# A change to a kernel

A Trainium2 kernel in Tile. Each change is traced through the code before it is run; then its result is given, and at the end why.

## The inputs

From the reference program:

~~~python
D_MODEL = 1024
BATCH = 1
SEQ = 256
DEPTH = 1
GRID_W = 64
CTX_LEN = 256
RET_HEADS = 8
RET_QK_DIM = 64
RET_V_DIM = 128
RET_QK_WIDTH = RET_HEADS * RET_QK_DIM
RET_V_WIDTH = RET_HEADS * RET_V_DIM
CHUNK = 128
ROPE_BASE = 10000.0
FOURIER_GROUPS = 4
FOURIER_GROUP_DIM = 128
FOURIER_WIDTH = FOURIER_GROUPS * FOURIER_GROUP_DIM
Q_OFF = 0
K_OFF = Q_OFF + RET_QK_WIDTH
V_OFF = K_OFF + RET_QK_WIDTH
G_OFF = V_OFF + RET_V_WIDTH
F_OFF = G_OFF + RET_V_WIDTH
IN_COLS = F_OFF + FOURIER_WIDTH
N_BRANCHES = 2
FFN_DIM = 2816
CONV_W = 3
N_MOD = 6
EPS = 1e-6
CHUNK_2 = 64
RMS_EPS = 1e-6
RW_HEADS = 8
RW_HEAD_DIM = 64
RW_WIDTH = RW_HEADS * RW_HEAD_DIM
RW_DECAY_LORA = 64
RW_AAA_LORA = 64
RW_GATE_LORA = 128
RW_GN_EPS = 64e-5
ML_HEADS = 4
ML_HEAD_DIM = 128
ML_WIDTH = ML_HEADS * ML_HEAD_DIM
ML_CONV = 4
ML_NORM_EPS = 1e-5
N_BRANCH = 2
PEER_HEADS = 8
PEER_KEYS = 128
PEER_EXPERTS = PEER_KEYS * PEER_KEYS
PEER_QDIM = 256
PEER_HALF = PEER_QDIM // 2
PEER_TOPK = 16
def setup_inputs(seed=0):
    out = dict(first_inputs(seed))
    for name, value in second_inputs(seed + 1).items():
        if name != "x":
            out[name + "_2"] = value
    return out
def setup_inputs(seed=0):
    import zlib
    import numpy as np
    out = dict(_drawn_inputs(seed))
    spreads = {}
    factors = {'b_mod': 2.731,
     'b_branch_gate': 36.556,
     'conv_b': 6.423,
     'norm1_g_2': 2.767,
     'rw_a0_2': 3.164,
     'rw_k_k_2': 64.0,
     'rw_k_a_2': 4.749,
     'rw_gn_w_2': 41.584,
     'rw_gn_b_2': 41.92,
     'ml_conv_q_b_2': 59.304,
     'ml_conv_k_b_2': 63.312,
     'ml_b_i_2': 64.0,
     'ml_norm_w_2': 39.84,
     'gate_b_2': 7.488,
     'norm2_g_2': 25.536,
     'final_g_2': 7.718}
    for name, (base, spread) in spreads.items():
        noise = np.random.default_rng([zlib.crc32(name.encode()), seed]).standard_normal(out[name].shape)
        drawn = base * np.exp(spread * noise) if base else spread * noise
        out[name] = __import__('jax').numpy.asarray(drawn.astype(out[name].dtype))
    for name, factor in factors.items():
        out[name] = (out[name] * factor).astype(out[name].dtype)
    return out
~~~

## The kernel

This version passes the check below. Parts that the changes do not touch are left out, as marked.

~~~python
import math
from contextlib import ExitStack
import numpy as np
import concourse.bass as bass
import concourse.tile as tile
from concourse import mybir
from concourse._compat import with_exitstack
F32 = mybir.dt.float32
F32R = mybir.dt.float32r
BF16 = mybir.dt.bfloat16
U32 = mybir.dt.uint32
AF = mybir.ActivationFunctionType
ALU = mybir.AluOpType
AX = mybir.AxisListType
PSUM = bass.MemoryType.PSUM
P = 128
T = 256
D = 1024
KT = D // P
NB = T // P
RH = 8
FFN = 2816
NUP = 11
TOPK = 16
PH = 8
# ... lines 26 to 31 left out
def _blob(parts):
# ... lines 33 to 40 left out
    return np.ascontiguousarray(np.concatenate(arrs, axis=1)), cols
def _consts1():
# ... lines 43 to 45 left out
    row = (t // 64).astype(np.float32)
    col = (t % 64).astype(np.float32)
    ang = np.concatenate([row[:, None] * inv, col[:, None] * inv], axis=-1).astype(np.float32)
# ... lines 49 to 57 left out
    dl = np.concatenate([np.cos(al)[:, :129], np.sin(al)[:, 1:128]], axis=1) / 16.0
    ad = 2 * np.pi * np.outer(p, p) / P
    dd = np.concatenate([np.cos(ad), -np.sin(ad), np.sin(ad)], axis=1) / math.sqrt(P)
    global _DFT
    _DFT = np.ascontiguousarray(np.concatenate([dl[:P], dl[P:], dd], axis=1).astype(np.float32))
# ... lines 63 to 68 left out
def _consts2():
    p = np.arange(P)
    t = np.arange(T)
    same = (p[:, None] // 64) == (p[None, :] // 64)
    strict = same & (p[:, None] < p[None, :])
    incl = same & (p[:, None] <= p[None, :])
    lev = []
# ... lines 76 to 81 stand in the diff
    hst = np.zeros((8, 4, P))
    for tl in range(4):
        hst[2 * tl + p // 64, tl, p] = 1
    sel4 = np.zeros((4, 4, P))
    for h in range(4):
        sel4[h, h, :] = 1
    fsel = np.zeros((8, 4))
    for h in range(4):
        fsel[4 + h, h] = 1
# ... lines 91 to 98 stand in the diff
    ]
def _cols(v):
    return np.asarray(v).reshape(-1, P).T
def _vec1(i):
    lk = np.arange(P)[:, None] + P * np.arange(2)[None, :]
    parts = [
        ("bmod", _cols(i["b_mod"][0])), ("n1w", _cols(i["norm1_w"][0])), ("n2w", _cols(i["norm2_w"][0])),
        ("fnw", _cols(i["final_norm_w"])), ("bbg", _cols(i["b_branch_gate"][0])),
        ("cw", np.stack([_cols(i["conv_w"][0, j]) for j in range(3)], axis=1)),
# ... lines 108 to 110 left out
        ("cv", np.stack([_cols(i["c"][0]), _cols(i["c_ctx"])], axis=2)),
        ("wl", np.stack([255 - lk, lk], axis=1)),
    ]
    return parts
def _vec2(i):
    g = lambda n: i[n + "_2"][0]
    parts = [
# ... lines 118 to 120 left out
        ("cqw", np.stack([_cols(g("ml_conv_q_w")[j]) for j in range(4)], axis=1)), ("cqb", _cols(g("ml_conv_q_b"))),
        ("ckw", np.stack([_cols(g("ml_conv_k_w")[j]) for j in range(4)], axis=1)), ("ckb", _cols(g("ml_conv_k_b"))),
# ... lines 123 to 129 left out
def _layout(i):
# ... lines 131 to 134 left out
    io = np.ascontiguousarray(np.stack([np.eye(P), np.ones((P, P)), np.ones((P, P)), np.tile(np.arange(P), (P, 1))], axis=1).astype(np.float32))
    ft = lambda x: np.ascontiguousarray(x.T.reshape(KT, P, T).transpose(1, 0, 2))
    wup = i["w_up"][0]
    wup = np.concatenate([np.concatenate([wup[:, j * 256:(j + 1) * 256], wup[:, FFN + j * 256:FFN + (j + 1) * 256]], axis=1)
                          for j in range(NUP)], axis=1)
    w2 = i["w_in_2"][0]
    a = {
        "xt": ft(i["x"][0]), "ct": ft(i["ctx"][0]),
        "vec1": v1, "con1": k1, "cv2": v2, "io": io, "dft": _DFT,
        "lora": np.ascontiguousarray(np.concatenate(
            [np.concatenate([i["rw_w_up_2"][0], i["rw_a_up_2"][0]], axis=0), i["rw_g_up_2"][0]], axis=1)),
# ... lines 146 to 155 left out
        "uv": np.ascontiguousarray(np.concatenate([i["peer_u_2"][0], i["peer_v_2"][0]], axis=1)),
# ... lines 157 to 160 left out
def pulls(work, n):
    def f():
        for _ in range(n):
            next(work, None)
    return f
class _Slots:
    def __init__(self, classes):
        self.classes = sorted(classes)
        self.pool = {c: pool for c, _, pool in classes}
        self.free_ = {c: [f"s{c}_{i}" for i in range(n)] for c, n, _ in classes}
        self.at = {}
    def __call__(self, shape, name, dt=F32):
        n = int(np.prod(shape[1:])) * 4
        c = next(c for c, *_ in self.classes if c >= n)
        tag = self.free_[c].pop(0)
        t = self.pool[c].tile(shape, dt, tag=tag, name=name)
        self.at[name] = (c, tag)
        return t
    def free(self, *names):
        for n in names:
            c, tag = self.at.pop(n)
            self.free_[c].append(tag)
class _Builder:
# ... lines 184 to 189 left out
        if self.dbg is not None and name in self.dbg:
            self.nc.sync.dma_start(self.dbg[name], ap)
    def ps(self, name, dt=F32):
        return self.pp.tile([P, 512], dt, tag="b", name=name, bufs=4)
    def psd(self, name):
        return self.pp.tile([P, 512], F32, tag="d", name=name, bufs=4)
    def tmp(self, shape, name, dt=F32):
        n = int(np.prod(shape[1:]))
        tag, bufs = next(x[1:] for x in ((64, "t0", 8), (256, "t1", 6), (512, "t2", 4)) if x[0] >= n)
        return self.tp.tile(shape, dt, tag=tag, name=name, bufs=bufs)
    def split(self, src, h, l):
        self.nc.scalar.copy(h, src)
# ... lines 202 to 213 left out
    def mm_b(self, ps, w, xs, k0, kts, c0, start, stop, n=P):
        nc, (xh, xl), (wh, wl) = self.nc, xs, w
        for k in range(kts):
            s, e = start and k == 0, stop and k == kts - 1
            p, q = wh[:, k, c0:c0 + n], wl[:, k, c0:c0 + n]
            nc.tensor.matmul(ps, p, xh[:, k0 + k, :], start=s, stop=False, skip_group_check=True)
            nc.tensor.matmul(ps, p, xl[:, k0 + k, :], start=False, stop=False, skip_group_check=True)
            nc.tensor.matmul(ps, q, xh[:, k0 + k, :], start=False, stop=e, skip_group_check=True)
# ... lines 222 to 229 left out
    def lin(self, src, kts, n, bs=(), as_=(), beside=None):
        for _ in self.lin_units(src, kts, n, bs, as_, beside):
            pass
    def lin_units(self, src, kts, n, bs=(), as_=(), beside=None):
        pb = [[self.psd("psb").rearrange("p (a t) -> p a t", a=2) for _ in range(n // 256)] for _ in bs]
        pa = [[self.psd("psa") for _ in range(NB)] for _ in as_]
        st = min(1024 // n, kts)
        for k0 in range(0, kts, st):
            w = self.ahead.pop(0) if self.ahead or src is None else self.weights(src[:, k0:k0 + st], n, st)
            if beside is not None:
                beside()
            s, e = k0 == 0, k0 + st == kts
            for (x, _), pl in zip(bs, pb):
                for i in range(n // P):
                    self.mm_b(pl[i // 2][:, i % 2], w, x, k0, st, i * P, s and i % 2 == 0, e)
            for (x, _), pl in zip(as_, pa):
                for b in range(NB):
                    self.mm_a(pl[b][:, :n], w, x, k0, st, b, n, s, e)
            yield
        for (_, f), pl in zip(bs, pb):
            for i, ps in enumerate(pl):
                f(ps, 2 * i)
        for (_, f), pl in zip(as_, pa):
            for b, ps in enumerate(pl):
                f(ps[:, :n], b)
    def squares(self, xt, last=0, warm=False):
        nc = self.nc
        self.pss = self.ps("pss") if self.busy else self.psd("pss")
        for k in range(KT):
            sq = self.tmp([P, T], "sq")
# ... lines 260 to 268 left out
    def rstd(self, xt, sums=None):
# ... lines 270 to 272 left out
        for _ in sums:
            pass
        ps = self.pss
        r = self.tmp([P, T], "rstd")
# ... lines 277 to 279 left out
    def rstd2(self, xt, w, r):
        nc = self.nc
        ps = self.psd("pss")
        for k in range(KT):
            sq = self.tmp([P, T], "sq")
# ... lines 285 to 288 left out
        q = self.tmp([P, T], "rstd")
        nc.scalar.activation(q, ps[:, :T], AF.Sqrt, bias=self.eps2, scale=1.0 / D)
        nc.vector.reciprocal(q, q)
        ps = self.psd("psrr").rearrange("p (a t) -> p a t", a=2)
        for i in range(2):
            nc.tensor.matmul(ps[:, i], self.ident[:, 64 * i:64 * i + 1].to_broadcast([P, P]), q, start=True, stop=True)
        nc.scalar.copy(r, ps)
    def norming(self, xt, r, mul, add, h, l):
        nc = self.nc
        for k in range(KT):
            t = self.tmp([P, T], "nt")
# ... lines 300 to 327 left out
    def rope(self, dst, scale):
        nc = self.nc
        def consume(ps, n0):
            s = self.tmp([P, 2, T], "rs")
# ... lines 332 to 335 left out
            u = self.tmp([P, 2, T], "ru")
            nc.vector.tensor_mul(u, pr, self.C1("sin")[:, None, :].to_broadcast([P, 2, T]))
            d = dst[:, n0:n0 + 2]
            nc.vector.tensor_mul(d, s, self.C1("cos")[:, None, :].to_broadcast([P, 2, T]))
            nc.vector.tensor_add(d, d, u)
        return consume
    def block1(self, xt):
        nc, tc, a, S = self.nc, self.tc, self.a, self.S
        V = self.V1
        xct = S([P, KT, T], "xct")
        ident, ones = self.ident, self.ones
# ... lines 347 to 357 left out
        def mod_first(j):
            ps = self.ps("psm")
            for k0 in range(0, KT, 2):
                wh, wl = self.weights(a["wmod"][j][:, k0:k0 + 2])
                for k in range(2):
                    s, e = k0 + k == 0, k0 + k == KT - 1
                    nc.tensor.matmul(ps[:4], cs2[:, k0 + k], wh[:, k], start=s, stop=e, skip_group_check=True)
                    nc.tensor.matmul(ps[:2], cs2[:, k0 + k, :2], wl[:, k], start=False, stop=e, skip_group_check=True)
                if k0 + 2 < KT:
                    yield
            row = self.tmp([4, 512], "mrow")
            nc.scalar.copy(row, ps[:4])
            pt = self.ps("pst").rearrange("p (n c) -> p n c", c=4)
            for n in range(4):
                nc.tensor.transpose(pt[:, n, :], row[:, n * P:(n + 1) * P], ident[:4, :4])
            js = slice(4 * j, 4 * j + 4)
            t = self.tmp([P, 4, 2], "mt")
            nc.vector.tensor_add(t, pt[:, :4, :2], V("bmod")[:, js, None].to_broadcast([P, 4, 2]))
# ... lines 376 to 378 left out
        def mod_rest():
# ... lines 380 to 399 left out
            S.free("macc0", "macc1")
# ... lines 401 to 403 left out
        def scales(j):
            js = slice(4 * j, 4 * j + 4)
            for i, m in enumerate((mod, modc)):
# ... lines 407 to 412 left out
        for i, (p, d) in enumerate((("dfp", "dfr"), ("dbp", "dbr"))):
# ... lines 414 to 427 left out
        nc.sync.dma_start(xt, a["xt"])
        r = self.rstd(xt)
        first = mod_first(2)
        pulls(first, 4)()
        scales(0)
        hc = tuple(S([P, KT, T], "hc" + i, F32R) for i in "hl")
# ... lines 434 to 439 stand in the diff
        gf = self.lin_units(a["win"][6], KT, 512, as_=[(hx, fcopy)])
        second = mod_first(1), mod_first(3)
        work = {"s": soon, "m": second[0], "n": second[1], "q": gq, "f": gf}
        for i in START:
            if i == "x":
                nc.sync.dma_start(xct, a["ct"])
# ... lines 446 to 451 left out
            elif i == "l":
                self.C1 = C = self.blob(a["con1"], self.v1c[1], "con1", "blob", self.wid)
# ... lines 454 to 456 left out
        kt = S([P, 4, T], "kt")
        kw = S([P, 2, 2, 512], "kw")
        def kctx(ps, b):
            ps = ps.rearrange("p (h d) -> p h d", h=8)
            for i in range(2):
                nc.vector.tensor_mul(kw[:, i, b].rearrange("p (h d) -> p h d", h=8), ps,
                                     wctx[:, i, b, :, None].to_broadcast([P, 8, 64]))
# ... lines 464 to 468 left out
        self.lin(a["win"][1], KT, 512, bs=[(hx, self.rope(kt, 1.0))], as_=[(hc, kctx)], beside=pulls(late, 2))
        S.free("xct")
        v = S([P, 2, D], "v")
        vc = S([P, 2, D], "vc")
        for j in range(2):
            def copy_to(dst, j=j):
                def f(ps, b):
                    nc.scalar.copy(dst[:, b, j * 512:(j + 1) * 512], ps)
# ... lines 477 to 490 stand in the diff
        self.dump("kt", kt)
        self.dump("st", st)
# ... lines 493 to 499 stand in the diff
                    nc.scalar.activation(qd[:, i], C(n), AF.Exp, scale=lgp[:, i, h // 2:h // 2 + 1])
                    nc.vector.tensor_mul(qd[:, i], qd[:, i], qt[:, h // 2])
            e = self.tmp([P, 384], "toe")
            nc.vector.tensor_scalar(e, C("toepb"), lgr[:, 1, h:h + 1], None, op0=ALU.mult)
            nc.vector.scalar_tensor_tensor(e, C("toepa"), lgr[:, 0, h:h + 1], e, op0=ALU.mult, op1=ALU.add)
            nc.scalar.activation(e, e, AF.Exp)
            nc.vector.tensor_add(e[:, 128:256], e[:, 128:256], ident)
# ... lines 507 to 513 stand in the diff
                q = po[:, b * P:(b + 1) * P]
# ... lines 515 to 527 stand in the diff
                nc.scalar.activation(gs[:, b, j * 512:(j + 1) * 512], ps, AF.Silu)
            self.lin(a["win"][4 + j], KT, 512, as_=[(hx, silu)], beside=beside)
        gr = S([P, KT, T], "gr")
        gf = S([P, KT, T], "gf")
        for j in range(4):
            def gates(ps, n0, j=j):
                for i in range(2):
                    n = 4 * j + n0 + i
                    nc.scalar.activation((gr if n < 8 else gf)[:, n % 8], ps[:, i], AF.Sigmoid, bias=V("bbg")[:, n:n + 1])
            self.lin(a["wbg"][j], KT, 512, bs=[(hx, gates)], beside=beside)
        foh = S([P, 4, T], "foh", F32R)
        fol = S([P, 4, T], "fol", F32R)
        dl = self.tmp([P, 2, T], "dl")
        nc.gpsimd.dma_start(dl, a["dft"][:, :512].rearrange("p (b t) -> p b t", b=2))
        dd = self.tmp([P, 3, P], "dd")
        nc.gpsimd.dma_start(dd, a["dft"][:, 512:].rearrange("p (a e) -> p a e", a=3))
        for g in range(4):
# ... lines 545 to 547 left out
            s = self.tmp([P, 2, T], "fs")
            nc.scalar.copy(s[:, 0], ps[:, :T])
            nc.vector.tensor_copy(s[:, 1, :127], ps[:, 127:0:-1])
            nc.vector.tensor_copy(s[:, 1, 127:254], ps[:, 255:128:-1])
            pz = self.ps("psz")
            for i, (w, x) in enumerate(((0, s[:, 0, :129]), (0, s[:, 1, :127]), (1, s[:, 0, 129:]), (2, s[:, 1, 127:254]))):
                o0, o1 = ((0, 129), (129, 256), (1, 128), (129, 256))[i]
# ... lines 555 to 561 stand in the diff
        for b in range(2):
            for h in range(RH):
                hs = slice(h * P, (h + 1) * P)
                nc.vector.tensor_scalar(o[:, b, hs], o[:, b, hs], stat[:, b, h, 0:1], rs[:, b, h:h + 1],
                                        op0=ALU.subtract, op1=ALU.mult)
            nc.vector.tensor_mul(o[:, b], o[:, b], gs[:, b])
        roh, rol = (self.hp.tile([P, KT, T], F32R, tag=i, name="ro" + i) for i in "hl")
        for b in range(2):
            for q in range(2):
                pt = self.ps("pstr").rearrange("p (a t) -> p a t", a=4)
                for i in range(4):
                    nc.tensor.transpose(pt[:, i], o[:, b, (4 * q + i) * P:(4 * q + i + 1) * P], ident)
                self.split(pt, roh[:, 4 * q:4 * q + 4, b * P:(b + 1) * P], rol[:, 4 * q:4 * q + 4, b * P:(b + 1) * P])
        S.free("gs", "o")
        mh, ml = self.merge(beside, gr, gf, (a["wro"], KT, (roh, rol)), (a["wfo"], 4, (foh, fol)))
        S.free("foh", "fol", "gr", "gf")
        sums = self.squares(xt, last=3, warm=True)
        def half():
            yield beside()
            yield beside()
            for _ in range(2):
                for _ in range(2):
                    next(sums)
                yield beside()
        half = pulls(half(), 1)
        for j in range(2):
# ... lines 588 to 591 left out
            self.lin(a["wo"][j], KT, 512, bs=[((mh, ml), yout)], beside=half if j else beside)
        S.free("mh", "ml")
        self.dump("x1", xt)
        for _ in rest:
# ... lines 596 to 601 left out
        acc = [self.ps("acc").rearrange("p (a t) -> p a t", a=2) for _ in range(4)]
        def down(j, fh, fl):
# ... lines 604 to 608 left out
            S.free("fh%d" % j, "fl%d" % j)
# ... lines 610 to 612 left out
        nc.vector.tensor_copy(sc[:, :, 1], f2[:, :, None].to_broadcast([P, KT, 64]))
        late = []
        for j in range(NUP):
            act = {}
            def conv(ps, n0, j=j):
                cv = self.tmp([P, 2, T], "cv")
# ... lines 619 to 624 left out
            self.lin(a["wup"][j], KT, 512, bs=[(h2, conv)], beside=None if j else pulls(soon, 2))
# ... lines 626 to 639 left out
    def merge(self, beside, gr, gf, one, two):
        nc, S = self.nc, self.S
        for j in range(2):
# ... lines 643 to 645 left out
            self.lin(two[0][j], two[1], 512, bs=[(two[2], first)], beside=beside)
# ... lines 647 to 649 left out
        for j in range(2):
# ... lines 651 to 655 left out
            self.lin(one[0][j], one[1], 512, bs=[(x, second)], beside=beside)
        return mh, ml
    def block2(self, xt, C, V):
        nc, tc, a, S = self.nc, self.tc, self.a, self.S
# ... lines 660 to 664 left out
        r = self.tmp([P, 2, T], "rstd2")
# ... lines 666 to 673 left out
        chain = self.chain(hx, soon, xt, r, C, V)
# ... lines 675 to 678 left out
        def vcopy(ps, b):
            nc.scalar.copy(va[:, b, :, :P], ps.rearrange("p (h d) -> p h d", h=4))
# ... lines 681 to 696 left out
        for n, m in BESIDE:
            w, bs, as_ = lins[n]
            self.lin(w, KT, 512, bs=bs, as_=as_, beside=pulls(chain, m))
        while self.yr is None:
            next(chain)
        def last():
            for _ in chain:
# ... lines 704 to 706 left out
        S.free("yrh", "yrl", "ymh", "yml", "gr", "gf")
# ... lines 708 to 716 left out
        for j in range(2):
# ... lines 718 to 720 left out
            self.lin(a["wo2"][j], KT, 512, bs=[((mh, ml), yout)], beside=pulls(work, 1) if j else None)
        for i in range(4):
            self.ahead.append(self.weights(a["wqa"][i // 2][:, 4 * (i % 2):4 * (i % 2) + 4], 256, 4))
        for _ in work:
            pass
        S.free("mh", "ml")
        self.dump("x4", xt)
    def chain(self, hx, soon, xt, r, C, V):
        heads = self.mlstm(C, V)
        for i, _ in enumerate(self.rwkv(hx, soon, xt, r, C, V)):
            yield
            if i == GATES:
                self.ml_gates(hx, C, V)
# ... lines 734 to 737 left out
    def rwkv(self, hx, soon, xt, r, C, V):
        nc, tc, a, S = self.nc, self.tc, self.a, self.S
        ident, rp = self.ident, self.cp
        omu = rp.tile([P, 14], F32, name="omu")
        nc.vector.tensor_scalar(omu, V("mu"), -1.0, 1.0, op0=ALU.mult, op1=ALU.add)
        def shift(dst, m0, by=None):
            def consume(ps, n0):
                if by is not None:
                    u = self.tmp([P, 2, T], "zu")
                    nc.vector.tensor_mul(u, ps, by[:, None, :].to_broadcast([P, 2, T]))
# ... lines 748 to 753 left out
        zl = self.tmp([P, 2, T], "zl")
        raw, work = self.raw
        both = r[:, 1]
        def ahead():
            pulls(work, 4)()
            yield
            for _ in work:
                pass
            self.rstd2(xt, self.sc, r)
            S.free("sc")
            yield
            for _ in range(3):
                pulls(soon, 2)()
                yield
            for _ in soon:
# ... lines 769 to 771 left out
        self.lin(a["wlo"][0], KT, 256, bs=[(raw, shift(zl, 12, both))], beside=beside)
        self.early()
        zk = S([P, 4, T], "zk")
        self.lin(a["wrw"][1], KT, 512, bs=[(raw, shift(zk, 4, both))], beside=beside)
        S.free("rawh", "rawl")
# ... lines 777 to 782 left out
        first = self.rwkv_first(zl, zk, z, C, V)
        self.lin(a["wrw"][0], KT, 512, bs=[(hx, shift(zr, 0))], beside=pulls(first, 1))
        self.lin(a["wrw"][2], KT, 512, bs=[(hx, shift(zv, 8))], beside=pulls(first, 1))
        for _ in first:
            pass
        lw, at, gt, kk, nr = (z[n] for n in ("lw", "at", "gt", "kk", "nr"))
        yield
        kr = S([P, 4, 2, 2, P], "kr")
        bz = [S([P, 4, 4, 64], "bz%d" % b) for b in range(2)]
        bon, vs = at, lw
# ... lines 793 to 796 left out
        half = lambda x: x.rearrange("p (c t) -> p c t", c=2)
        for n in range(4):
            c = math.exp(-0.5)
            cl = self.tmp([P, T], "cl")
            nc.vector.tensor_tensor_scan(cl, C("reset"), lw[:, n], 0.0, op0=ALU.mult, op1=ALU.add)
            pm = self.tmp([P, T], "pm")
            nc.vector.tensor_sub(pm, cl, lw[:, n])
            nc.scalar.activation(pm, pm, AF.Exp, scale=-c)
            pd = self.tmp([P, T], "pd")
            nc.scalar.activation(pd, cl, AF.Exp, scale=-c)
            nc.scalar.activation(cl, cl, AF.Exp, scale=c)
            nc.scalar.copy(pend[:, n], pd.rearrange("p (c t) -> p c t", c=4)[:, :, 63])
            ps = self.ps("psn")
            nc.tensor.matmul(ps[:, :T], C("hst")[:, n], nr, start=True, stop=True)
            nc.vector.tensor_mul(kk[:, n], kk[:, n], ps[:, :T])
            nc.vector.tensor_mul(kr[:, n, :, 0], sp(kk[:, n]), sp(pm))
            nc.vector.tensor_mul(kr[:, n, :, 1], sp(zr[:, n]), sp(pd))
            bt = self.tmp([P, T], "bt")
            nc.vector.tensor_mul(bt, kk[:, n], at[:, n])
            for b in range(2):
                bs = slice(b * P, (b + 1) * P)
                nc.vector.tensor_mul(bz[b][:, n, ::3], half(bt[:, bs]), half(cl[:, bs]))
            nc.scalar.activation(at[:, n], at[:, n], AF.Identity, bias=oka[:, n:n + 1], scale=V("ka")[:, n:n + 1])
            nc.vector.tensor_mul(zk[:, n], zk[:, n], at[:, n])
            sq = self.tmp([P, T], "sqb")
            nc.vector.scalar_tensor_tensor(sq, zr[:, n], V("rk")[:, n:n + 1], zk[:, n], op0=ALU.mult, op1=ALU.mult)
            ps = self.ps("psbo")
            nc.tensor.matmul(ps[:, :T], C("bones"), sq, start=True, stop=True)
            nc.vector.tensor_mul(bon[:, n], ps[:, :T], zv[:, n])
            for b in range(2):
                bs = slice(b * P, (b + 1) * P)
                nc.vector.tensor_mul(bz[b][:, n, 1:3], half(zk[:, n, bs]), half(cl[:, bs]))
                for c in range(2):
                    nc.scalar.copy(vs[:, n, b * P + c * 64:b * P + c * 64 + 64], zv[:, n, b * P + 64 - c * 64:b * P + P - c * 64])
            yield
        S.free("kkn", "zr", "zk", "zv")
        zs = [self.cp.tile([P, 4, 64], F32, name="zs%d" % i) for i in range(4)]
        nc.vector.memset(zs[0], 0.0)
        yt = S([P, 4, T], "yt")
        mts = [S([P, 4, 4, P], "mt%d" % i) for i in range(2)]
# ... lines 837 to 842 stand in the diff
            for name in (("z0", "z1", "v", "q"), ("z0", "v", "q"))[b]:
                d = S([P, 4, P], "tm" + name)
                ps = self.ps("pstm").rearrange("p (a t) -> p a t", a=4)
                for n in range(4):
                    src = {"z0": bz[b][:, n, :2].rearrange("p a t -> p (a t)"), "z1": bz[b][:, n, 2:].rearrange("p a t -> p (a t)"),
                           "v": vs[:, n, bs], "q": kr[:, n, b, 0]}[name]
                    nc.tensor.transpose(ps[:, n], src, ident)
# ... lines 850 to 857 stand in the diff
                    ps = self.ps("psmt").rearrange("p (h c a t) -> p h c a t", h=2, c=2, a=2)
                    for x in range(2):
                        n = 2 * g + x
                        for c in range(2):
                            nc.tensor.matmul(ps[:, x, c], bz[b][rows, n, 2 * c:2 * c + 2].rearrange("p a t -> p (a t)"),
                                             kr[rows, n, b, :, c * 64:c * 64 + 64], start=True, stop=True)
                    for c in range(2):
                        for k in range(2):
                            r0 = 64 * (c ^ k)
                            src = slice(r0, r0 + 64)
                            nc.vector.tensor_mul(mts[g][src, i::2, 2 * k:2 * k + 2, c * 64:c * 64 + 64], ps[src, :, c],
                                                 C("rwmask")[src, None, :, r0:r0 + 64].to_broadcast([64, 2, 2, 64]))
# ... lines 870 to 916 stand in the diff
                ch = 2 * b + half
                tr = slice(64 * half, 64 * half + 64)
                if ch == 0:
                    nc.vector.tensor_copy(u[tr], uv[tr])
                else:
                    split2 = lambda x: x.rearrange("p (n a d) -> p a n d", n=4, a=2)
                    for i in range(2):
                        ps = self.ps("psu").rearrange("p (n d) -> p n d", n=8)
                        rows = slice(64 * i, 64 * i + 64)
                        for n in range(4):
                            nc.tensor.matmul(ps[tr, n], ktt[rows, n, tr], zs[ch][rows, n], start=True, stop=True)
                        nc.vector.tensor_sub(split2(u)[tr, i], split2(uv)[tr, i], ps[tr, :4])
                if ch < 3:
                    z = zs[ch + 1]
                    for i, (y, tx) in enumerate(((tm["v"], slice(64 - 64 * half, P - 64 * half)), (u, tr))):
                        ps = self.ps("psz2").rearrange("p (n d) -> p n d", n=8)
                        for h in range(RH):
                            rows = slice(64 * (h % 2), 64 * (h % 2) + 64)
                            hs = slice(h * 64, (h + 1) * 64)
                            nc.tensor.matmul(ps[rows, h // 2], tm["z%d" % half][tx, hs], y[tx, hs], start=True, stop=True)
# ... lines 937 to 955 stand in the diff
        for n in range(4):
            y = yt[:, n]
            ps = self.ps("psgn")
            nc.tensor.matmul(ps[:, :T], C("bones"), y, start=True, stop=True)
            nc.vector.scalar_tensor_tensor(y, ps[:, :T], -1.0 / 64, y, op0=ALU.mult, op1=ALU.add)
            sq = self.tmp([P, T], "sqg")
            nc.scalar.activation(sq, y, AF.Square)
            nc.tensor.matmul(pv[:8, :T], C("hs")[:, n], sq, start=n == 0, stop=n == 3)
            if n % 2:
                yield
        rs = self.tmp([8, T], "rsg")
        nc.scalar.activation(rs, pv[:8, :T], AF.Sqrt, bias=self.eps_gn[:8], scale=1.0 / 64)
        nc.vector.reciprocal(rs, rs)
        for n in range(4):
            y = yt[:, n]
            ps = self.ps("psgn")
            nc.tensor.matmul(ps[:, :T], C("hst")[:, n], rs, start=True, stop=True)
# ... lines 973 to 978 left out
        self.dump("yrw", yt)
        S.free("yt", "at", "grw")
        self.yr = yrh, yrl
    def rwkv_first(self, zl, zk, z, C, V):
        nc, a, S = self.nc, self.a, self.S
# ... lines 984 to 987 left out
        lw = S([P, 4, T], "lw")
        at = S([P, 4, T], "at")
        gt = S([P, 4, T], "grw")
        for n in range(4):
            cs = slice(n * P, (n + 1) * P)
            ps = self.ps("psl")
            nc.tensor.matmul(ps[:, :T], lora[:64, cs], zl[:64, 0], start=True, stop=True)
            nc.scalar.activation(lw[:, n], ps[:, :T], AF.Sigmoid, bias=V("w0")[:, n:n + 1])
# ... lines 996 to 1000 left out
            nc.scalar.copy(gt[:, n], ps[:, :T])
# ... lines 1002 to 1005 left out
        for n in range(4):
            nc.vector.tensor_scalar(kk[:, n], zk[:, n], V("kk")[:, n:n + 1], None, op0=ALU.mult)
            sq = self.tmp([P, T], "sqk")
            nc.scalar.activation(sq, kk[:, n], AF.Square)
            nc.tensor.matmul(pn[:8, :T], C("hs")[:, n], sq, start=n == 0, stop=n == 3)
# ... lines 1011 to 1015 left out
        z.update(lw=lw, at=at, gt=gt, kk=kk, nr=nr)
        yield
    def ml_gates(self, hx, C, V):
        nc, a = self.nc, self.a
        ident, mp = self.ident, self.cp
        ps = self.ps("psi")
        self.mm_b(ps[:8, :T], self.weights(a["wif"][0], 8, KT), hx, 0, KT, 0, True, True, 8)
        zi = self.tmp([8, T], "zi")
        nc.scalar.copy(zi, ps[:8, :T])
        pf = self.ps("psfg")
        nc.tensor.matmul(pf[:4, :T], C("fsel"), zi, start=True, stop=True)
        fg = self.tmp([4, T], "fgate")
        nc.vector.tensor_scalar(fg, pf[:4, :T], V("bf"), None, op0=ALU.add)
        ea = self.tmp([4, T], "ea")
# ... lines 1030 to 1033 left out
        bc = self.tmp([4, T], "bc")
        nc.vector.tensor_tensor_scan(bc, self.onesrow[:4], fg, 0.0, op0=ALU.mult, op1=ALU.add)
        gr = self.tmp([4, T], "grr")
# ... lines 1037 to 1039 left out
        mm = self.tmp([4, T], "mm")
        nc.vector.tensor_add(mm, bc, rho)
        gc = mp.tile([P, 2, 2, 4], F32, name="gc")
        ps = self.ps("psgc").rearrange("p (a c) -> p a c", c=4)
        for i, s in enumerate((gr, mm)):
            for b in range(2):
                nc.tensor.transpose(ps[:, 2 * i + b, :], s[:, b * P:(b + 1) * P], ident[:4, :4])
# ... lines 1047 to 1064 left out
    def mlstm(self, C, V):
        nc, tc, a, S = self.nc, self.tc, self.a, self.S
        ident, mp = self.ident, self.cp
        qt, kt, og, va, rho, gc = self.pre["mq"], self.pre["mk"], self.pre["og"], self.va, self.rho, self.gc
# ... lines 1069 to 1071 left out
        for h in range(4):
            pr = self.ps("psrho")
            nc.tensor.matmul(pr[:, :T], C("sel4")[:, h], rho, start=True, stop=True)
            pts = []
            for s in range(2):
                t0 = s * P
                n = T - t0
                e = self.tmp([P, T], "me")
                nc.vector.tensor_scalar(e[:, :n], pr[:, t0:T], gc[:, 0, s, h:h + 1], 0.0, op0=ALU.subtract, op1=ALU.max)
                nc.scalar.activation(e[:, :n], e[:, :n], AF.Exp, scale=-1.0)
                nc.vector.tensor_mul(e[:, :P], e[:, :P], C("causal"))
                ps = self.ps("psms")
                nc.tensor.matmul(ps[:, :n], kt[:, h, t0:t0 + P], qt[:, h, t0:], start=True, stop=True)
                pt = self.tmp([P, T], "mpt")
                nc.vector.tensor_mul(pt[:, :n], ps[:, :n], e[:, :n])
                pts.append(pt)
            for b in range(2):
# ... lines 1089 to 1092 left out
                bs = self.tmp([P, 6], "mbs")
                nc.vector.bn_stats(bs, po[:, :P])
                nc.vector.bn_aggr(stat[:, b, h], bs)
                nc.scalar.copy(num[:, b, h], po[:, :P])
            yield
        S.free("mq", "mk")
    def mlstm_end(self, V):
        nc, S, ident, mp = self.nc, self.S, self.ident, self.cp
# ... lines 1101 to 1104 left out
        for h in (1, 3):
            hs = slice(h - 1, h + 1)
            d, r = den[:, :, hs], vr[:, :, hs]
            nc.vector.tensor_max(d, d, gc[:, 1, :, hs])
            nc.vector.reciprocal(d, d)
            nc.vector.tensor_mul(r, stat[:, :, hs, 1], d)
# ... lines 1111 to 1114 left out
            for g in (h - 1, h):
# ... lines 1116 to 1118 left out
                for b in range(2):
                    nc.tensor.transpose(ps[:, b * P:(b + 1) * P], num[:, b, g], ident)
# ... lines 1121 to 1123 left out
        S.free("num")
        self.dump("yml", og)
        S.free("og")
        self.ym = ymh, yml
    def first_queries(self, xt):
        nc = self.nc
        self.acc = [[self.ps("acc") for _ in range(2)] for _ in range(NB)]
# ... lines 1131 to 1133 left out
        for h in range(2):
            q = qs[:, 4 * h:4 * h + 4].rearrange("p (i b) t -> p i (b t)", i=2)
            def cq(ps, n0):
                nc.scalar.copy(q, ps)
            self.lin(self.a["wqa"][h], KT, 256, bs=[(self.scaled, cq)])
            for b in range(NB):
# ... lines 1140 to 1143 left out
                nc.scalar.copy(s, ps[:, :2])
# ... lines 1145 to 1147 left out
            for b in range(NB):
                for k in range(KT):
                    nc.tensor.matmul(self.acc[b][k // 4][:, k % 4 * P:(k % 4 + 1) * P], xt[:, k, b * P:(b + 1) * P], self.ident,
                                     start=k % 4 == 0, stop=False, skip_group_check=True)
# ... lines 1152 to 1155 left out
    def topk(self, s, b, h0, nh):
# ... lines 1157 to 1170 left out
        nc.scalar.copy(sf, si)
# ... lines 1172 to 1174 left out
        for h in range(nh):
            nc.vector.tensor_add(cd[:, h], sv[:, 2 * h, :, None].to_broadcast([P, TOPK, TOPK]),
                                 sv[:, 2 * h + 1, None, :].to_broadcast([P, TOPK, TOPK]))
# ... lines 1178 to 1185 left out
        for w in range(2):
            oh = self.k2([P, nh, TOPK, TOPK], "oh", BF16)
            for h in range(nh):
                nc.vector.tensor_tensor(oh[:, h], pf[:, w, h, :, None].to_broadcast([P, TOPK, TOPK]),
                                        self.iota[:, None, :TOPK].to_broadcast([P, TOPK, TOPK]), op=ALU.is_equal)
                nc.vector.tensor_mul(oh[:, h], oh[:, h], sf[:, 2 * h + w, None, :].to_broadcast([P, TOPK, TOPK]))
            nc.vector.tensor_reduce(key[:, w], oh, axis=AX.X, op=ALU.add)
            if w == 0:
                yield
        hs = slice(h0, h0 + nh)
        ins = nc.vector.scalar_tensor_tensor(self.rows[b][:, hs], key[:, 0], float(P), key[:, 1], op0=ALU.mult, op1=ALU.add)
# ... lines 1197 to 1209 left out
    def experts(self):
        nc, a, kp, bp = self.nc, self.a, self.kp, self.bp
        ident, acc = self.ident, self.acc
        self.rows = [bp.tile([P, PH, TOPK], U32, name="rows%d" % b) for b in range(NB)]
# ... lines 1214 to 1216 left out
        n2 = bp.tile([P, 2 * D], F32, tag="uv", name="n2", bufs=RING)[:, :D]
# ... lines 1218 to 1273 left out
        tiles = {}
# ... lines 1275 to 1282 left out
            tiles[w] = t = bp.tile([P, 2 * D], F32, tag="uv", name="uv", bufs=RING)
# ... lines 1284 to 1302 left out
        def advance(j, i=None):
            st = streams[j]
# ... lines 1305 to 1354 left out
def tile_blocks(ctx, tc, a, v1c, v2c, out, dbg=None):
# ... lines 1356 to 1368 left out
    k.ident, k.ones, k.onesrow = io[:, 0], io[:, 1], io[:, 1:3].rearrange("p a t -> p (a t)")
# ... lines 1370 to 1372 left out
    with ExitStack() as c0:
        k.cp = c0.enter_context(tc.tile_pool(name="cb", bufs=1))
        pools = [c0.enter_context(tc.tile_pool(name=n, bufs=1)) for n in ("sb", "sa")]
        k.S = _Slots([(2048, 7, pools[1]), (4096, 12, held), (8192, 6, pools[0])])
# ... lines 1377 to 1382 left out
        C = V = k.blob(a["cv2"], v2c, "cv2", "blob", wid, nc.gpsimd)
        k.block2(xt, C, V)
        k.first_queries(xt)
    with ExitStack() as c1:
        k.bp = c1.enter_context(tc.tile_pool(name="w", bufs=1, reuse_waits="tile"))
# ... lines 1388 to 1401 left out
~~~

## The check

Each version is built for the chip and then run in the instruction-level simulator with its race detector on. The run must end, and the outputs must be finite and agree with the reference within bounds. A version can fail by a data race, a semaphore race, a deadlock, NaN or inf, wrong values, a read of memory that it has not written, or a refusal by the build. The simulator fills memory that was never written with NaN and refuses most reads of bytes that still belong to an earlier tile. Tile gives a tile its slot at its first write; tiles of one tag take their slots in the order in which the code first writes them, while other ready work may be reordered; a deadlock over slots is found when the kernel is built. The race detector takes semaphore waits and drains, with what follows from them, as order. Queue order serves between TensorE's matmuls and transposes, except in the row-tile case below; on another engine it does not order a compute instruction's write after an earlier compute instruction's read, whatever the distance. It also counts as data races, when nothing orders them, two engines on one PSUM bank and 32-partition quadrant, reads included; two matmuls from different row tiles of one tiling mode into one bank and quadrant; and two Pool instructions in which different Q7 cores both read or both write the same 16 partitions, the cores being counted from each operand's start partition. A wait on an engine's compute instruction covers its earlier compute instructions. Most reads of SBUF or PSUM bytes last written under another tensor's name are refused, padding included.

## Change 1, to the kernel above

~~~diff
--- before.py
+++ after.py
@@ -76,6 +76,7 @@
     for s in (1, 2, 4, 8, 16, 32):
         i, j = p[:, None], p[None, :]
         lev.append((i // (2 * s) == j // (2 * s)) & (i % (2 * s) >= s) & (j % (2 * s) < s))
+    half = lambda x: np.concatenate([x[:64, :64], x[64:, 64:]], axis=0)
     hs = np.zeros((P, 4, 8))
     for tl in range(4):
         hs[p, tl, 2 * tl + p // 64] = 1
@@ -91,8 +92,8 @@
     return [
         ("bones", same),
         ("rwmask", np.stack([strict, incl], axis=1)),
-        ("lev", np.stack(lev[1:], axis=1)),
-        ("lev1t", lev[0].T),
+        ("lev", np.stack([half(x) for x in lev[1:]], axis=1)),
+        ("lev1t", half(lev[0].T)), ("id64", half(np.eye(P))),
         ("hs", hs), ("hst", hst), ("sel4", sel4), ("fsel", fsel),
         ("reset", np.tile((t % 64 != 0), (P, 1))),
         ("causal", p[:, None] <= p[None, :]),
@@ -434,6 +435,9 @@
         hx, soon = self.normed(xt, r, m1[:, 0], mod[:, 0:8])
         qt = S([P, 4, T], "qt")
         f = S([P, 2, 512], "f")
+        qz = [S([P, 4, T], "qz%d" % i) for i in range(2)]
+        nc.gpsimd.memset(qz[0][64:], 0.0)
+        nc.gpsimd.memset(qz[1][:64], 0.0)
         def fcopy(ps, b):
             nc.scalar.copy(f[:, b], ps)
         gq = self.lin_units(a["win"][0], KT, 512, bs=[(hx, self.rope(qt, 0.125))])
@@ -477,14 +481,21 @@
                 return f
             self.lin(a["win"][2 + j], KT, 512, as_=[(hc, copy_to(vc)), (hx, copy_to(v))], beside=beside)
         S.free("hch", "hcl")
-        st = S([P, 2, 4, P], "st")
+        st = S([P, 2, RH, P], "st")
+        nc.gpsimd.memset(st[64:, :, ::2], 0.0)
+        nc.gpsimd.memset(st[:64, :, 1::2], 0.0)
+        for i in range(2):
+            r = slice(64 * i, 64 * i + 64)
+            nc.gpsimd.tensor_copy(qz[i][r], qt[r])
         for i in range(2):
             ps = self.ps("psst").rearrange("p (a e) -> p a e", a=4)
             for h in range(RH):
                 for b in range(2):
                     nc.tensor.matmul(ps[64 * (h % 2):64 * (h % 2) + 64, h // 2, :], kw[:, i, b, h * 64:(h + 1) * 64],
                                      vc[:, b, h * P:(h + 1) * P], start=b == 0, stop=b == 1)
-            nc.scalar.copy(st[:, i], ps)
+            for b in range(2):
+                r = slice(64 * b, 64 * b + 64)
+                nc.scalar.copy(st[r, i, b::2], ps[r])
         next(rest)
         S.free("kw", "vc")
         self.dump("qt", qt)
@@ -493,7 +504,6 @@
         stat = cp.tile([P, 2, RH, 2], F32, name="stat")
         o = S([P, 2, D], "o")
         for h in range(RH):
-            rows = slice(64 * (h % 2), 64 * (h % 2) + 64)
             if h % 2 == 0:
                 qd = self.tmp([P, 2, T], "qd")
                 for i, n in enumerate(("ip1", "rev")):
@@ -507,7 +517,7 @@
             ps = self.ps("pssc").rearrange("p (a t) -> p a t", a=2)
             pt = self.tmp([P, 2, T], "pt")
             for j in range(2):
-                nc.tensor.matmul(ps[:, j], kt[rows, h // 2, j * P:(j + 1) * P], qt[rows, h // 2, :], start=True, stop=True)
+                nc.tensor.matmul(ps[:, j], kt[:, h // 2, j * P:(j + 1) * P], qz[h % 2][:, h // 2, :], start=True, stop=True)
                 nc.vector.tensor_mul(pt[:, j], ps[:, j], e[:, 128:384] if j == 0 else e[:, 0:256])
             po = self.ps("pso")
             for b in range(2):
@@ -515,13 +525,14 @@
                 for j in range(2):
                     nc.tensor.matmul(q, pt[:, j, b * P:(b + 1) * P], v[:, j, h * P:(h + 1) * P], start=j == 0, stop=False)
                 for i in range(2):
-                    nc.tensor.matmul(q, qd[rows, i, b * P:(b + 1) * P], st[rows, i, h // 2, :], start=False, stop=i == 1)
+                    nc.tensor.matmul(q, qd[:, i, b * P:(b + 1) * P], st[:, i, h], start=False, stop=i == 1)
             for b in range(2):
                 bs = self.tmp([P, 6], "bs")
                 nc.vector.bn_stats(bs, po[:, b * P:(b + 1) * P])
                 nc.vector.bn_aggr(stat[:, b, h], bs)
             nc.scalar.copy(o[:, :, h * P:(h + 1) * P], po[:, :256].rearrange("p (b e) -> p b e", b=2))
         self.dump("o", o)
+        S.free("v", "kt", "qt", "st", "qz0", "qz1")
         gs = S([P, 2, D], "gs")
         for j in range(2):
             def silu(ps, b, j=j):
@@ -555,7 +566,6 @@
                 nc.tensor.matmul(pz[:, o0:o1], dd[:, w], x, start=i == 0, stop=i > 1, skip_group_check=True)
             self.split(pz[:, :T], foh[:, g], fol[:, g])
         S.free("f")
-        S.free("v", "kt", "qt", "st")
         rs = cp.tile([P, 2, RH], F32, name="rs8")
         nc.scalar.activation(rs, stat[:, :, :, 1], AF.Sqrt, bias=self.eps)
         nc.vector.reciprocal(rs, rs)
@@ -837,6 +847,9 @@
         mt = lambda h, i: mts[h // 4][:, h % 4, i]
         for x in mts:
             nc.gpsimd.memset(x, 0.0)
+        qz = S([P, 2, 4, P], "qz")
+        nc.gpsimd.memset(qz, 0.0)
+        chunks = [slice(64 * c, 64 * c + 64) for c in range(2)]
         for b in range(2):
             bs = slice(b * P, (b + 1) * P)
             tm = {}
@@ -850,8 +863,8 @@
                 nc.scalar.copy(d, ps)
                 tm[name] = d.rearrange("p n d -> p (n d)")
             yield
-            rt = S([P, RH, P], "rt")
-            tt = S([P, RH, P], "tt")
+            rtt = S([P, 2, RH, 64], "rtt")
+            rt, tt = rtt[:, 0], rtt[:, 1]
             for g in range(2):
                 for i in range(2):
                     rows = slice(64 * i, 64 * i + 64)
@@ -870,47 +883,55 @@
                 yield
             def turn():
                 for g in range(2):
-                    ps = self.ps("pstt").rearrange("p (a t) -> p a t", a=4)
+                    ps = [self.ps("pstt").rearrange("p (a t) -> p a t", t=64) for _ in chunks]
                     for y in range(4):
-                        nc.tensor.transpose(ps[:, y], rt[:, 4 * g + y], ident)
-                    nc.scalar.copy(tt[:, 4 * g:4 * g + 4], ps)
-            idb = ident[:, None, :].to_broadcast([P, 4, P])
+                        for c, r in enumerate(chunks):
+                            nc.tensor.transpose(ps[c][:64, y], rt[r, 4 * g + y], ident[r, r])
+                    for c, r in enumerate(chunks):
+                        nc.scalar.copy(tt[r, 4 * g:4 * g + 4], ps[c][:64, :4])
+            idb = C("id64")[:, None, :].to_broadcast([P, 4, 64])
             for g in range(2):
                 ys = slice(4 * g, 4 * g + 4)
-                nc.vector.tensor_mul(rt[:, ys], mts[g][:, :, 0], C("lev1t")[:, None, :].to_broadcast([P, 4, P]))
+                for r in chunks:
+                    nc.vector.tensor_mul(rt[r, ys], mts[g][r, :, 0, r], C("lev1t")[r, None, :].to_broadcast([64, 4, 64]))
                 nc.vector.tensor_sub(rt[:, ys], idb, rt[:, ys])
             turn()
             yield
             for lv in range(1, 6):
                 for g in range(2):
                     ys = slice(4 * g, 4 * g + 4)
-                    ps = self.ps("psq").rearrange("p (a t) -> p a t", a=4)
+                    ps = self.ps("psq").rearrange("p (a t) -> p a t", t=64)
                     for y in range(4):
                         nc.tensor.matmul(ps[:, y], mt(4 * g + y, 0), tt[:, 4 * g + y], start=True, stop=True)
-                    q = self.tmp([P, 4, P], "q")
-                    nc.vector.tensor_mul(q, ps, C("lev")[:, lv - 1, None, :].to_broadcast([P, 4, P]))
-                    p2 = self.ps("psr2").rearrange("p (a t) -> p a t", a=4)
+                    q = qz[:, g]
+                    for r in chunks:
+                        nc.vector.tensor_mul(q[r, :, r], ps[r, :4], C("lev")[r, lv - 1, None, :].to_broadcast([64, 4, 64]))
+                    p2 = self.ps("psr2").rearrange("p (a t) -> p a t", t=64)
                     for y in range(4):
                         nc.tensor.matmul(p2[:, y], q[:, y], rt[:, 4 * g + y], start=True, stop=True)
-                    nc.vector.tensor_sub(rt[:, ys], rt[:, ys], p2)
+                    nc.vector.tensor_sub(rt[:, ys], rt[:, ys], p2[:, :4])
                 if lv < 5:
                     turn()
                 yield
             ktt = S([P, 4, P], "ktt")
             u = S([P, 512], "u")
             uv = S([P, 512], "uv")
-            ps = self.ps("psk").rearrange("p (n t) -> p n t", n=4)
             pm = self.ps("psm2")
             for h in range(RH):
                 hs = slice(h * 64, (h + 1) * 64)
-                nc.tensor.matmul(ps[64 * (h % 2):64 * (h % 2) + 64, h // 2], tm["q"][:, hs], rt[:, h], start=True, stop=True)
                 nc.tensor.matmul(pm[:, hs], mt(h, 2), tm["v"][:, hs], start=True, stop=True)
-            nc.scalar.copy(ktt, ps)
             nc.scalar.copy(u, pm)
+            pk = [self.ps("psk").rearrange("p (n t) -> p n t", t=64) for _ in chunks]
+            for h in range(RH):
+                for c, r in enumerate(chunks):
+                    nc.tensor.matmul(pk[c][64 * (h % 2):64 * (h % 2) + 64, h // 2], tm["q"][r, h * 64:(h + 1) * 64], rt[r, h], start=True, stop=True)
+            for c, r in enumerate(chunks):
+                nc.scalar.copy(ktt[:, :, r], pk[c][:, :4])
             pu = self.ps("psu")
             for h in range(RH):
-                hs = slice(h * 64, (h + 1) * 64)
-                nc.tensor.matmul(pu[:, hs], rt[:, h], u[:, hs], start=True, stop=True)
+                for r in chunks:
+                    hs = slice(h * 64, (h + 1) * 64)
+                    nc.tensor.matmul(pu[r, hs], rt[r, h], u[r, hs], start=True, stop=True)
             nc.scalar.activation(uv, pu, AF.Copy, scale=-1.0)
             yield
             for half in range(2):
@@ -937,19 +958,23 @@
                         nc.vector.tensor_add(z, ps[:, :4], z if i else zs[ch])
                     nc.vector.tensor_mul(z, z, pend[:, :, ch:ch + 1].to_broadcast([P, 4, 64]))
                 yield
-            ps = self.ps("psy").rearrange("p (n t) -> p n t", n=4)
+            py = [self.ps("psy").rearrange("p (n t) -> p n t", n=4) for _ in range(2)]
+            at2 = lambda h: (slice(64 * (h % 2), 64 * (h % 2) + 64), h // 2, slice(h * 64, (h + 1) * 64))
             for h in range(RH):
-                rows = slice(64 * (h % 2), 64 * (h % 2) + 64)
-                hs = slice(h * 64, (h + 1) * 64)
-                n = h // 2
-                nc.tensor.matmul(ps[rows, n], tm["v"][:, hs], mt(h, 3), start=True, stop=False)
-                nc.tensor.matmul(ps[rows, n], u[:, hs], mt(h, 1), start=False, stop=False)
+                rows, n, hs = at2(h)
+                nc.tensor.matmul(py[h % 2][rows, n], tm["v"][:, hs], mt(h, 3), start=n == 0, stop=False, skip_group_check=True)
+                nc.tensor.matmul(py[h % 2][rows, n], u[:, hs], mt(h, 1), start=False, stop=False, skip_group_check=True)
+            for h in range(RH):
+                rows, n, hs = at2(h)
                 for half in range(2):
                     tr = slice(64 * half, 64 * half + 64)
-                    nc.tensor.matmul(ps[rows, n, tr], zs[2 * b + half][rows, n], kr[rows, n, b, 1, tr], start=False, stop=half == 1)
-            nc.scalar.copy(yt[:, :, bs], ps)
-            S.free("tmz0", *(("tmz1",) if b == 0 else ()), "tmv", "tmq", "rt", "tt", "ktt", "u", "uv")
-        S.free("kr", "bz0", "bz1", "lw", "mt0", "mt1")
+                    nc.tensor.matmul(py[h % 2][rows, n, tr], zs[2 * b + half][rows, n], kr[rows, n, b, 1, tr], start=False,
+                                     stop=n == 3 and half == 1, skip_group_check=True)
+            for i in range(2):
+                rows = at2(i)[0]
+                nc.scalar.copy(yt[rows, :, bs], py[i][rows])
+            S.free("tmz0", *(("tmz1",) if b == 0 else ()), "tmv", "tmq", "rtt", "ktt", "u", "uv")
+        S.free("kr", "bz0", "bz1", "lw", "mt0", "mt1", "qz")
         yrh = S([P, 4, T], "yrh", F32R)
         yrl = S([P, 4, T], "yrl", F32R)
         pv = self.ps("psgv")
~~~

### Trace

1. Hunks in order.
- `_consts2`: `half` packs the diagonal 64×64 blocks into [128,64]; `lev`, `lev1t` shrink, `id64` is new.
- block1: `qz0`, `qz1` ([P,4,T], 4096-byte class), halves zeroed by Pool.
- `st` becomes [P,2,8,P] (8192-byte class); Pool memsets, Pool copies `qt` to `qz`, ScalarE copies per half.
- Score and state matmuls use 128 rows.
- `S.free("v","kt","qt","st",…)` moves ahead of `gs`.
- rwkv: `qz` [P,2,4,P] zeroed; `rtt` [P,2,8,64]; `turn`, `psq`, `psr2`, `pk`, `pu`, `py` rewritten, all PSUM tag "b", bufs 4.

2. Slot counts, block1. Is a class exhausted? The 4096 class had `qt`, `f`, `kt`, `kw`, `st`; the allocation of the `macc` tiles is left out. It gains two and loses `st`, against 12. In the 8192 class (6), `xct`, `hch`, `hcl` are freed before `st`; live are `xt`, `v`, `vc`, `st`, then `o` after `vc` is freed, plus `hx` if it lives there. The allocation of `hx` is left out. After the moved free, `xt`, `gs`, `gr`, `gf`, `o` remain, one fewer than before. No visible line uses `v`, `kt`, `qt`, `st` after the new free.

3. Slot counts, rwkv. `rtt` is 2·8·64·4 = 4096 bytes and replaces two 4096 tiles; `qz` is 2·4·128·4 = 4096. Net zero. `mts` are 4·4·128·4 = 8192, unchanged.

4. Pool instructions in block1. The check counts cores from each operand's start partition. `memset(qz[0][64:])` and `memset(qz[1][:64])` write different tiles. `memset(st[64:, :, ::2])` writes partitions 64–127 with cores 0–3; `memset(st[:64, :, 1::2])` writes partitions 0–63 with cores 0–3. The partitions are disjoint, so these two memsets write no 16-partition group in common. The copies: i=0 writes `qz[0][0:64]`, reads `qt[0:64]`; i=1 writes `qz[1][64:128]`, reads `qt[64:128]`. Each is the complement of its memset, and the reads are disjoint. No pair qualifies.

5. Coverage and values of `st`, `qz`. Head h sits at `ps[64*(h%2):…, h//2]`. `st[r, i, b::2] = ps[r]` puts b=0 rows 0–63 into heads 0,2,4,6 and b=1 rows 64–127 into heads 1,3,5,7; shape [64,4,128] on both sides. The memsets cover the other halves. For h=3, `kt[:,1]` against `qz[1][:,1]` has rows 0–63 zero, so only head 3 contributes. `qd[:, i]` is fully written and `st[:, i, 3]` is zero on rows 0–63. Everything equals the old result, and `qt` is complete after the START loop that precedes the copies.

6. `turn`. For c=0 the transpose reads `rt[0:64, y]`, row tile 0, into `ps[0][:64]`; for c=1 it reads `rt[64:128]`, row tile 64, into `ps[1][:64]`. Two row tiles, two tiles, two banks: the row-tile rule is respected within one g. The copy `tt[64:128] ← ps[1][:64,:4]` shifts partitions on ScalarE; the Trainium skill does not say whether that is refused, so it stays a small open risk. Slots: both tiles of g=0 are read by ScalarE before g=1's reuse, and Tile places release waits. Two slots at a time out of four, plus any held "b" tile outside; no cycle appears.

7. Level loop. `mt(h,0)` is [128,128], block diagonal (memset 0, with a=0 written at `src=64c`, columns 64c). `matmul(ps[:, y], mt, tt[:, h])` gives [128,64]: rows of chunk c come only from rows of chunk c, which is the packed product. `q[r, :, r]` writes the diagonal blocks of `qz[:, g]`; off-diagonals stay 0 from the memset through both b. SBUF inputs `mts[g][r]` and `C("lev1t")[r]` start at the same partition, as do `idb` and `rt`. `p2[:, :4]` is fully written. Values match.

8. `pk`. `pk[0]` gets rows 0–63 operands only, `pk[1]` rows 64–127 only; outputs alternate column tiles 0 and 64. One row tile per bank. Both are written on all partitions, columns 0–255, before `ktt[:, :, r]` copies them. Closed by the per-chunk allocation.

9. `pu`. One tile: `nc.tensor.matmul(pu[r, hs], rt[r, h], u[r, hs], …)`. For h=0: r=0:64 is row tile 0, output partitions 0–63 (quadrants 0,1); r=64:128 is row tile 64, output partitions 64–127 (quadrants 2,3). For h=7 the same, columns 448–511. Two row tiles of one tiling mode write the same bank. Do they share a quadrant? The check counts "one bank and quadrant". Row tile 0 only touches quadrants 0–1 and row tile 64 only 2–3, so none is shared. The Trainium skill, "PSUM — Partial Sum Buffer", quotes the vendor forbidding different row tiles on one bank, while its measured error is per bank × quadrant; the check's wording follows the latter. Earlier users of that slot are separated by a read on another engine and the release wait. All 512 columns and 128 partitions are written, each with `start=True`.

10. `py`. `py[0]` holds even heads on partitions 0–63, `py[1]` odd heads on 64–127. First loop: 128-row matmuls. h=0 has `start=True` and clears the bits of quadrants 0–1 of its bank; h=2 (n=1) has `start=False` on columns 128–255, whose bits are clear, so it overwrites, and the `u` matmul adds. h=1 does the same on `py[1]`, quadrants 2–3. No later `start=True` hits those banks while they are live. Second loop: h even uses row tile 0 into `py[0]`, h odd uses row tile 64 into `py[1]`. One 64-row tile per bank; against the first loop the tiling mode differs (128×64 versus 64×64), so the rule on one tiling mode is not met. For h=1, row tile 64 accumulates on bytes written by full-row matmuls starting at row 0. The skill page "TensorE: Matmul & The Clock Gate" states that matmuls start and end in program order, and the old code had this same mixed sequence on `ps[rows, n, tr]`. The copies read only written rows: `py[i][rows]`.

11. Reorder of `pm` and `u`. `pm` is written for all heads and copied to `u` before `pu` reads it. Of the "b" tiles `pm`, `pk[0]`, `pk[1]`, `pu` at most three are live at once, since `pu` needs `u`, the copy of `pm`; each is released by a copy that depends only on its own matmuls. No slot cycle follows. The rwkv `memset(qz)` follows the `mts` memsets on other tiles, all starting at partition 0; the wait for the slot's earlier tile is Tile's release.

12. Weighing. No certain fault was found. The riskiest new access is `matmul(pu[r, hs], rt[r, h], u[r, hs])`, two row tiles in one bank, closed by `pu[r, …]` keeping them on disjoint quadrants. Lesser risks are the partition-shifting ScalarE copy in `turn`, the mixed modes on `py`, and unseen slot counts. The version is expected to pass.

Verdict before the run: it passes the check (chance of passing: 66 in 100).

### Result

The version passed the check.

## Why change 1 passed

A near version failed with a data race:

~~~text
PsumBankConflict: PSUM bank conflict (core 0): PE WRITE(psk_6844) and the earlier PE WRITE(psk_6844) both use PSUM bank 1, partitions 0-31, and nothing orders them: the earlier instruction is PE instruction #4316 and engine PE is only synchronized with PE instructions through #4301. PSUM collision: two Tensor Engine matmuls from different row tiles (stationary operands at SBUF partitions 0 and 64, tiling mode 64x64) write the same PSUM bank quadrant (partitions 0-63 and 0-63) without ordering. The PE array runs different row tiles of one tiling mode concurrently; on trn2 this is NRT error 1004 (PSUM_COLLISION) at 4 or more fp32 columns per matmul and silently wrong sums at 1-2 columns.
[cut]
~~~

From that version to this one (the hunks that bear on the fault; one other is left out):

~~~diff
--- before.py
+++ after.py
@@ -916,5 +917,4 @@
             u = S([P, 512], "u")
             uv = S([P, 512], "uv")
-            ps = self.ps("psk").rearrange("p (n t) -> p n t", n=4)
             pm = self.ps("psm2")
             for h in range(RH):
@@ -922,11 +922,13 @@
                 nc.tensor.matmul(pm[:, hs], mt(h, 2), tm["v"][:, hs], start=True, stop=True)
             nc.scalar.copy(u, pm)
-            for r in chunks:
-                for h in range(RH):
-                    nc.tensor.matmul(ps[64 * (h % 2):64 * (h % 2) + 64, h // 2, r], tm["q"][r, h * 64:(h + 1) * 64], rt[r, h], start=True, stop=True)
-            nc.scalar.copy(ktt, ps)
+            pk = [self.ps("psk").rearrange("p (n t) -> p n t", t=64) for _ in chunks]
+            for h in range(RH):
+                for c, r in enumerate(chunks):
+                    nc.tensor.matmul(pk[c][64 * (h % 2):64 * (h % 2) + 64, h // 2], tm["q"][r, h * 64:(h + 1) * 64], rt[r, h], start=True, stop=True)
+            for c, r in enumerate(chunks):
+                nc.scalar.copy(ktt[:, :, r], pk[c][:, :4])
             pu = self.ps("psu")
-            for r in chunks:
-                for h in range(RH):
+            for h in range(RH):
+                for r in chunks:
                     hs = slice(h * 64, (h + 1) * 64)
                     nc.tensor.matmul(pu[r, hs], rt[r, h], u[r, hs], start=True, stop=True)
~~~

In rwkv the change splits the 128-row `psk` and `psu` matmuls and the transposes in `turn` each into two 64-row ones, row tiles 0 and 64; `psq`, `psr2`, `pm` and the first `py` loop stay at 128 rows. The deciding rule comes from the check and the message: two matmuls from different row tiles of one tiling mode must not write one bank and quadrant without ordering, and queue order does not separate them.

The near version had one `psk` tile and wrote `ps[64 * (h % 2):…, h // 2, r]` for both `r`. The output partitions follow `h`, the row tile follows `r`, so even heads put row tiles 0 and 64 on partitions 0–63 of one bank, in different columns. That matches the message: `psk_6844` twice, stationary operands at partitions 0 and 64, mode 64x64. The old kernel's single `psk` was safe because its operands `tm["q"][:, hs]` spanned all 128 rows.

`pk = [self.ps("psk")… for _ in chunks]` gives each row tile its own bank.

`pu` still holds both row tiles in one bank, on quadrants 0–1 and 2–3. The check accepts that. The Trainium skill, "PSUM — Partial Sum Buffer", quotes the vendor forbidding different row tiles on one bank without the quadrant qualifier, though its measured collision is per bank × quadrant. On the chip this is not run.

The trace in hindsight. Step 8 decided it: "One row tile per bank… Closed by the per-chunk allocation" names exactly what the near version lacked. Step 2 is false about `kw`: [P,2,2,512] is 2·2·512·4 = 8192 bytes, so it belongs to the 8192 class and is live there beside `xt`, `v`, `vc` and `st` until `S.free("kw", "vc")`; these five still fit the six slots as far as the printed lines show. Step 12 ranked `pu` as riskiest; the near version's run points to `psk` instead. The result settles, for the check only, the doubts over `pu` (step 9), the partition-shifting ScalarE copy (step 6) and the mixed tiling modes on `py` (step 10). Step 2 rested on left-out allocations (`hx`, `macc`), step 5 on the partly left-out START loop, and step 10 partly on the old code's same sequence.

To carry over. When a 128-row matmul is split into two 64-row ones, list for each PSUM tile the row tile and output quadrants of every matmul. Disjoint columns do not help: two row tiles of one tiling mode must not reach one bank and quadrant without a wait or an explicit drain between them; separate PSUM tiles or disjoint quadrants avoid the pair.
